# A change to a kernel

A Trainium2 kernel in raw Bass for eight cores. Each change is traced through the code before it is run; then its result is given, and at the end why.

## The inputs

From the reference program:

~~~python
D_MODEL = 1024
BATCH = 8
SEQ = 2048
DEPTH = 2
CHUNK = 64
N_MIXERS = 2
N_LAYERS_A = (DEPTH + 1) // 2
N_LAYERS_B = DEPTH // 2
RMS_EPS = 1e-6
GLA_HEADS = 4
KEY_DIM = D_MODEL // 2
VALUE_DIM = D_MODEL
HEAD_K = KEY_DIM // GLA_HEADS
HEAD_V = VALUE_DIM // GLA_HEADS
GATE_RANK = 16
GATE_NORMALIZER = 16.0
PROJ_A = 2 * KEY_DIM + 2 * VALUE_DIM + GATE_RANK
SPLITS_A = (KEY_DIM, 2 * KEY_DIM, 2 * KEY_DIM + VALUE_DIM, 2 * KEY_DIM + 2 * VALUE_DIM)
CONV_DIM = D_MODEL
CONV_WIDTH = 3
D_FF = 2816
FFN_CONV_WIDTH = 3
kernel_name = 'hybrid_gla_shortconv_convffn_trunk'
def setup_inputs(seed: int = 0) -> dict:
    key = jax.random.key(seed)
    ks = jax.random.split(key, 20)
    nrm = jax.random.normal
    f32 = jnp.float32
    d = D_MODEL
    return {
        'x': nrm(ks[0], (BATCH, SEQ, d), f32),
        'a_norm': 1.0 + 0.05 * nrm(ks[1], (N_LAYERS_A, d), f32),
        'a_w_in': nrm(ks[2], (N_LAYERS_A, d, PROJ_A), f32) * d ** -0.5,
        'a_w_gate_up': nrm(ks[3], (N_LAYERS_A, GATE_RANK, KEY_DIM), f32) * GATE_RANK ** -0.5,
        'a_b_gate': 0.1 * nrm(ks[4], (N_LAYERS_A, KEY_DIM), f32),
        'a_gn': 1.0 + 0.05 * nrm(ks[5], (N_LAYERS_A, VALUE_DIM), f32),
        'a_w_out': nrm(ks[6], (N_LAYERS_A, VALUE_DIM, d), f32) * VALUE_DIM ** -0.5,
        'b_norm': 1.0 + 0.05 * nrm(ks[7], (N_LAYERS_B, d), f32),
        'b_w_in': nrm(ks[8], (N_LAYERS_B, d, 3 * CONV_DIM), f32) * d ** -0.5,
        'b_conv': nrm(ks[9], (N_LAYERS_B, CONV_WIDTH, CONV_DIM), f32) * CONV_WIDTH ** -0.5,
        'b_w_out': nrm(ks[10], (N_LAYERS_B, CONV_DIM, d), f32) * CONV_DIM ** -0.5,
        'f_norm': 1.0 + 0.05 * nrm(ks[11], (DEPTH, d), f32),
        'f_w_up': nrm(ks[12], (DEPTH, d, 2 * D_FF), f32) * d ** -0.5,
        'f_conv': nrm(ks[13], (DEPTH, FFN_CONV_WIDTH, D_FF), f32) * FFN_CONV_WIDTH ** -0.5,
        'f_w_down': nrm(ks[14], (DEPTH, D_FF, d), f32) * D_FF ** -0.5,
        'final_norm': 1.0 + 0.05 * nrm(ks[15], (d,), f32),
    }
~~~

## The kernel

This version passes the check below. Parts that the changes do not touch are left out, as marked.

~~~python
import numpy as np
import concourse.bass as bass
import concourse.mybir as mybir
from concourse.bass_utils import run_bass_kernel_spmd
F32 = mybir.dt.float32
BF16 = mybir.dt.bfloat16
AF = mybir.ActivationFunctionType
ALU = mybir.AluOpType
D = 1024
T = 2048
NCORES = 8
KC = 8
DFF = 2816
NJ = 22
EPS = 1e-6
HEADS = 4
DK = 128
DV = 256
# ... lines 19 to 23 left out
for _name, _n in [("a_gn", 8), ("b_conv0", 8), ("b_conv1", 8), ("b_conv2", 8),
# ... lines 25 to 28 left out
NV = _c
NCONST = 128 + 128 + 2
GNORM = {"a_norm": 0, "f_norm0": 1, "b_norm": 2, "f_norm1": 3, "final_norm": 4}
NTT = T // 128
NXTM = 3
SEG = 512
A_WV, A_HA = 0, 0
A_RING, A_WQ, A_WK, A_WO = 16384, 16384, 24576, 32768
A_WR, A_XNA = 49152, 49152
A_XNB = 65536
A_S1 = 81920
A_S2, A_HB = 98560, 98560
ARENA = 129280
class Tok:
    __slots__ = ("sem", "val")
    def __init__(self, sem, val):
        self.sem = sem
        self.val = val
class Buf:
    __slots__ = ("name", "w", "r")
    def __init__(self, name=""):
        self.name = name
        self.w = None
        self.r = {}
    def inherit(self, old):
        for t in ([old.w] if old.w is not None else []) + list(old.r.values()):
            if t.sem not in self.r or self.r[t.sem].val < t.val:
                self.r[t.sem] = t
class Q:
# ... lines 58 to 64 left out
    def wait(self, tok):
        if tok is None:
            return
        if self.seen.get(tok.sem, 0) >= tok.val:
            return
        self.eng.wait_ge(tok.sem, tok.val)
        self.seen[tok.sem] = tok.val
    def deps(self, reads, writes):
        for b in reads:
            self.wait(b.w)
        for b in writes:
            if b.w is not None and not (self.is_pe and b.w.sem is self.sem):
                self.wait(b.w)
            for s, t in b.r.items():
                if s is self.sem:
                    continue
                self.wait(t)
    def done(self, ins, reads, writes):
        self.n += 1
        ins.then_inc(self.sem, 1)
# ... lines 85 to 91 left out
    def op(self, reads, writes, fn):
        self.deps(reads, writes)
        return self.done(fn(), reads, writes)
class DmaQ:
# ... lines 96 to 101 left out
    def wait(self, tok):
        if tok is None:
            return
        if self.seen.get(tok.sem, 0) >= tok.val:
            return
        self.eng.wait_ge(tok.sem, tok.val)
        self.seen[tok.sem] = tok.val
    def dma(self, out, in_, reads, writes, extra_waits=(), transpose=False):
        for t in extra_waits:
            self.wait(t)
        for b in reads:
            self.wait(b.w)
        for b in writes:
            self.wait(b.w)
            for t in b.r.values():
                self.wait(t)
        k = self.i % len(self.sems)
        self.i += 1
        self.cnt[k] += 16
        sem = self.sems[k]
        if transpose:
            self.eng.dma_start_transpose(out=out, in_=in_).then_inc(sem, 16)
        else:
            self.eng.dma_start(out=out, in_=in_).then_inc(sem, 16)
        tok = Tok(sem, self.cnt[k])
        for b in reads:
            b.r[sem] = tok
        for b in writes:
            b.w = tok
            b.r = {}
        return tok
# ... lines 133 to 135 left out
        self.buf = buf
# ... lines 137 to 166 left out
class Prog:
    def __init__(self):
# ... lines 169 to 172 left out
        self.vecs_d = dt("vecs", [128, NV], F32, kind="ExternalInput").ap()
        self.consts_d = dt("consts", [128, NCONST], F32, kind="ExternalInput").ap()
        self.gam_d = dt("gam", [5, D], F32, kind="ExternalInput").ap()
        self.a_w_in = dt("a_w_in", [D, PROJ_A], F32, kind="ExternalInput").ap()
        self.a_wgu = dt("a_wgu", [17, 512], F32, kind="ExternalInput").ap()
# ... lines 178 to 182 left out
        self.out = dt("out", [T, D], F32, kind="ExternalOutput").ap()
# ... lines 184 to 187 left out
        self.sp = DmaQ(nc, nc.sync, "sp", 24)
        self.spo = DmaQ(nc, nc.sync, "spo", NTT)
        self.pool = DmaQ(nc, nc.gpsimd, "pool", NSLOT)
        self.X = nc.alloc_sbuf_tensor("X", [128, NTT, D], F32)
        self.bX = [[Buf("X%d_%d" % (i, n)) for n in range(2)] for i in range(NTT)]
        self.vecs = nc.alloc_sbuf_tensor("vecs_sb", [128, NV], F32)
        self.consts = nc.alloc_sbuf_tensor("consts_sb", [128, NCONST], F32)
# ... lines 195 to 200 stand in the diff
        self.SS = nc.alloc_sbuf_tensor("ss", [128, NXTM], F32)
        self.RST = nc.alloc_sbuf_tensor("rst", [128, NXTM], F32)
        self.XTM = [nc.alloc_sbuf_tensor("xtm%d" % i, [128, D], BF16) for i in range(NXTM)]
        self.bSS = [Buf("ss") for _ in range(NXTM)]
        self.bRST = [Buf("rst") for _ in range(NXTM)]
        self.bXTM = [Buf("xtm") for _ in range(NXTM)]
        self.nnorm = 0
        self.DEC = nc.alloc_sbuf_tensor("dec", [128, HEADS, T // CH], F32)
        self.HAL = nc.alloc_sbuf_tensor("hal", [128, 4, 2], F32)
        self.bHAL = [Buf("hal") for _ in range(4)]
        self.base = nc.sbuf_base
        nc.alloc_sbuf_tensor("arena", [128, ARENA // 2], BF16)
        self.regions = []
        self.PS = nc.alloc_psum_tensor("PS", [128, 8, 512], F32)
        self.bPS = [Buf("ps%d" % i) for i in range(8)]
# ... lines 216 to 219 left out
        self.ident = self.consts[:, 0:128]
# ... lines 221 to 223 left out
    def at(self, name, off, shape, dtype, nbuf=1):
        self._uid = self._uid + 1
        size = int(np.prod(shape[1:])) * (4 if dtype == F32 else 2)
        assert off + size <= ARENA
        t = self.nc.alloc_sbuf_tensor_at("%s_u%d" % (name, self._uid), shape, dtype, offset=self.base + off)
        bufs = [Buf(name) for _ in range(nbuf)]
        for lo, hi, old in self.regions:
            if lo < off + size and off < hi:
                for o in old:
                    for n in bufs:
                        n.inherit(o)
        self.regions.append((off, off + size, bufs))
        return t, bufs
    _uid = 0
    def bank(self, n=1, of=None):
        best = min((of or (self.pairs if n > 1 else self.singles))[::n], key=lambda b: max(self.bank_age[b:b + n]))
        for b in range(best, best + n):
            self.bank_age[b] = self.bank_clock
            self.bank_clock += 1
        return best
    def vcol(self, name, j=0):
        c = VC[name] + j
        return self.vecs[:, c:c + 1]
    def barrier(self):
        qs = [self.pe, self.act, self.dve]
        for q in qs:
            for p in qs + [self.gp]:
                if p is not q and p.n > 0:
                    q.wait(Tok(p.sem, p.n))
    def evac_alt(self, idx):
        return self.act if idx % 2 == 0 else self.dve
    def copy_on(self, q, out, in_, reads, writes):
        if q is self.act:
            return q.op(reads, writes, lambda: self.nc.scalar.copy(out, in_))
        return q.op(reads, writes, lambda: self.nc.vector.tensor_copy(out, in_))
    def load_gamma(self, name):
        g = GNORM[name] % 2
        self.sp.dma(self.GB[g][:], self.gam_d[GNORM[name]:GNORM[name] + 1, :].to_broadcast([128, D]),
                    [], [self.bGB[g]])
    def build(self):
# ... lines 264 to 272 stand in the diff
        self.load_gamma("f_norm1")
        self.sconv(lambda i: self.norm_tile("f_norm1", i))
        self.load_gamma("final_norm")
        self.ffn(1, [], self.final_tile)
        for t in self.out_toks:
            self.sp.wait(t)
        for t in self.out_toks[-1:]:
            self.pe.wait(t)
    def xn(self, kc, t, n=4):
        return self.XN[t // 8][:, kc, (t % 8) * 128:(t % 8 + n) * 128]
    def rstd_tile(self, i):
        nc = self.nc
        s = self.nnorm % NXTM
# ... lines 286 to 305 stand in the diff
        s = self.rstd_tile(i)
        ov = self.out.rearrange("(i p) d -> i p d", p=128)
        self.dve.op(self.bX[i] + [self.bRST[s], self.bGB[g]], self.bX[i], lambda: nc.vector.scalar_tensor_tensor(
            self.X[:, i, :], self.X[:, i, :], self.RST[:, s:s + 1], self.GB[g][:], ALU.mult, ALU.mult))
# ... lines 310 to 316 stand in the diff
        nc = self.nc
        rd = list(by)
        for k in range(nk):
            rd += w[k].buf
        for n in range(2):
            b = self.bank()
            def mmd():
                ins = None
                for k in range(nk):
                    ins = nc.tensor.matmul(self.PS[:, b, :], Y[:, k, yi * 128:(yi + 1) * 128],
                                           w[k].ap[:, n * 512:(n + 1) * 512],
                                           start=(k == 0), stop=(k == nk - 1))
                return ins
            self.pe.op(rd, [self.bPS[b]], mmd)
            xs = self.X[:, i, n * 512:(n + 1) * 512]
            self.dve.op([self.bPS[b], self.bX[i][n]], [self.bX[i][n]],
                        lambda: nc.vector.tensor_tensor(xs, xs, self.PS[:, b, :], ALU.add))
    def ffn(self, l, left, next_tile):
        nc = self.nc
        groups = [(0, 8), (8, 7), (15, 7)]
        wup = self.f_w_up[l].rearrange("(kc p) c -> p kc c", p=128)
        wdn = self.f_w_down[l].rearrange("(j p) c -> j p c", p=128)
        cw = lambda tap, j: self.vcol("f_conv%d%d" % (l, tap), j)
        HAL, bHAL = self.HAL, self.bHAL
        H = [None, None]
        bH = [None, None]
        G, A, bG, bA = [None, None], [None, None], [None, None], [None, None]
# ... lines 344 to 353 stand in the diff
        first = True
        for (g0, gn) in groups:
            jj = 0
            while jj < gn:
                nb = min(4, gn - jj)
                j0 = g0 + jj
                self.ring.align()
                pieces = [2, 2] if first and left else [nb]
                wg, wu = {}, {}
                o = 0
                for p in pieces:
                    g = self.ring.load(wup[:, :, (j0 + o) * 128:(j0 + o + p) * 128], 128, [KC, p * 128])
                    u = self.ring.load(wup[:, :, DFF + (j0 + o) * 128:DFF + (j0 + o + p) * 128], 128, [KC, p * 128])
                    for q in range(p):
                        wg[o + q], wu[o + q] = (g, q), (u, q)
                    o += p
                for hh in range(2):
                    for jb in range(nb):
                        j = j0 + jb
                        s = unit % 2
                        unit += 1
                        if hh == 1 and first:
                            while left:
                                left.pop(0)()
                            first = False
                            self.attention_done()
                            H[1], bH[1] = self.at("ffn_h", A_HB, [128, 8, 1024], BF16, 8)
                        pb = self.bank(2)
                        pu = self.bank(2)
                        def mm(w, bank0):
                            blk, q = w
                            ins = None
                            for kc in range(KC):
                                for t in range(2):
                                    ins = nc.tensor.matmul(
                                        self.PS[:, bank0 + t, :], blk.ap[:, kc, q * 128:(q + 1) * 128],
                                        self.xn(kc, hh * 8 + t * 4), start=(kc == 0), stop=(kc == KC - 1))
                            return ins
                        rxn = self.bXN[hh * 8:hh * 8 + 8]
                        psg = self.PS[:, pb:pb + 2, :]
# ... lines 394 to 404 stand in the diff
                        self.act.op(bg, [bA[s]], lambda: nc.scalar.activation(a[:], psg, AF.Copy, scale=cw(2, j)))
                        self.act.op(bg, [bG[s]], lambda: nc.scalar.copy(gb[:, 2:2 + 1024], psg))
                        if hh == 0:
                            self.dve.op([], [bG[s]], lambda: nc.vector.memset(gb[:, 0:2], 0.0))
                            self.act.op([bG[s]], [bHAL[jb]], lambda: nc.scalar.copy(HAL[:, jb, :], gb[:, 1024:1026]))
                        else:
                            self.act.op([bHAL[jb]], [bG[s]], lambda: nc.scalar.copy(gb[:, 0:2], HAL[:, jb, :]))
                        self.dve.op([bG[s], bA[s]], [bA[s]], lambda: nc.vector.scalar_tensor_tensor(
# ... lines 413 to 421 stand in the diff
            last = g0 == groups[-1][0]
            for i in range(NTT):
                self.proj_tile(H[i // 8], [bH[i // 8][k] for k in range(gn)], wd, gn, i, i % 8)
                if last and i >= 1:
                    next_tile(i - 1)
            if last:
                next_tile(NTT - 1)
    def sconv(self, next_tile):
        nc = self.nc
        Y, bY = [], []
        for hh, off in ((0, A_HA), (1, A_HB)):
            t, bufs = self.at("sc_y", off, [128, KC, 1024], BF16, KC * 2)
            Y.append(t)
            bY.append(bufs)
        Cs, bC, A, bA, Bs, bB, Zb, bZ = [], [], [], [], [], [], [], []
        for i in range(2):
            for (ts, bs, off, n) in ((Cs, bC, 0, 512), (A, bA, 4096, 512), (Bs, bB, 8192, 512), (Zb, bZ, 12288, 514)):
                t, (bf,) = self.at("sc_s", A_S1 + off + i * (2048 if n == 512 else 2080), [128, n], F32)
                ts.append(t)
                bs.append(bf)
        win = self.b_w_in.rearrange("(kc p) c -> p kc c", p=128)
        wout = self.b_w_out.rearrange("(j p) c -> j p c", p=128)
        cw = lambda tap, j: self.vcol("b_conv%d" % tap, j)
        NB = 2
        for j0 in range(0, KC, NB):
# ... lines 447 to 449 left out
            for jb in range(NB):
                j = j0 + jb
                for tt in range(4):
                    s = tt % 2
                    pb = [self.bank() for _ in range(3)]
                    def mm(w, bank):
                        ins = None
                        for kc in range(KC):
                            ins = nc.tensor.matmul(self.PS[:, bank, :], w.ap[:, kc, jb * 128:(jb + 1) * 128],
                                                   self.xn(kc, tt * 4), start=(kc == 0), stop=(kc == KC - 1))
                        return ins
# ... lines 461 to 470 left out
                    self.dve.op([bC[s], self.bPS[pb[2]]], [bZ[s]], lambda: nc.vector.tensor_tensor(
                        Zb[s][:, 2:514], Cs[s][:], self.PS[:, pb[2], :], ALU.mult))
                    self.act.op([bZ[s]], [bA[s]], lambda: nc.scalar.activation(
                        A[s][:], Zb[s][:, 2:514], AF.Copy, scale=cw(2, j)))
                    self.dve.op([bZ[s], bA[s]], [bA[s]], lambda: nc.vector.scalar_tensor_tensor(
                        A[s][:], Zb[s][:, 1:513], cw(1, j), A[s][:], ALU.mult, ALU.add))
                    self.dve.op([bZ[s], bA[s]], [bA[s]], lambda: nc.vector.scalar_tensor_tensor(
                        A[s][:], Zb[s][:, 0:512], cw(0, j), A[s][:], ALU.mult, ALU.add))
                    self.dve.op([bA[s], bB[s]], [bY[tt // 2][j * 2 + tt % 2]], lambda: nc.vector.tensor_tensor(
                        Y[tt // 2][:, j, tt % 2 * 512:(tt % 2 + 1) * 512], A[s][:], Bs[s][:], ALU.mult))
        self.ring.align()
        wo = [self.ring.load(wout[kc], 128, [D]) for kc in range(KC)]
        for i in range(NTT):
            self.proj_tile(Y[i // 8], [bY[i // 8][k * 2 + i // 4 % 2] for k in range(KC)], wo, KC, i, i % 8)
            if i >= 1:
                next_tile(i - 1)
        next_tile(NTT - 1)
    def gla_start(self):
        nc = self.nc
# ... lines 490 to 505 stand in the diff
        self.Wq, self.bWq = self.at("wq", A_WQ, [128, KC, 512], BF16)
        self.Wk, self.bWk = self.at("wk", A_WK, [128, KC, 512], BF16)
        self.Wv, self.bWv = self.at("wv", A_WV, [128, 2, KC, 512], BF16, 2)
        self.Wr, self.bWr = self.at("wr", A_WR, [128, 2, KC, 512], BF16, 2)
        self.Wo, self.bWo = self.at("wo", A_WO, [128, KC, D], BF16, KC)
        o = A_S1
        self.SP, self.bSP = self.at("gl_sp", o, [128, 2, 512], F32, 2)
        o += 4096
        self.GL, (self.bGL,) = self.at("gl_gl", o, [32, SEG], BF16)
        self.WGU, (self.bWGU,) = self.at("gl_wgu", o + 1024, [32, 512], BF16)
        self.Wg, (self.bWg,) = self.at("gl_wg", o + 2048, [128, KC, 16], BF16)
        o += 2304
        self.KD, self.bKD = self.at("gl_kd", o, [128, 2, 512], BF16, 2)
        self.V, self.bV = self.at("gl_v", o + 2048, [128, 2, 1024], BF16, 4)
        self.SB, self.bSB = self.at("gl_sb", o + 6144, [128, 2, HEADS, DV], BF16, 4)
        o = A_S2
        self.QT, self.bQT = self.at("gl_qt", o, [128, 2, HEADS, SEG], BF16, 2 * HEADS)
        self.SR, self.bSR = self.at("gl_sr", o + 8192, [128, KC, SEG], BF16, KC)
        self.S, self.bS = self.at("gl_s", o + 16384, [128, 2, HEADS, DV], F32, 2 * HEADS)
# ... lines 525 to 557 stand in the diff
        ps = self.PS[:, b, :]
        def mm():
            ins = None
            for kc in range(KC):
                ins = nc.tensor.matmul(out(ps), w(kc), rhs_tile(kc), start=(kc == 0), stop=(kc == KC - 1))
            return ins
        self.pe.op(bw, [self.bPS[b]], mm)
        consume(ps, self.bPS[b])
    def seg_xn(self, sg):
        t = 8 + sg % 2 * 4
        return (lambda kc: self.xn(kc, t)), self.bXN[t:t + 4]
    def g_gate(self, sg):
        nc = self.nc
        rhs, bx = self.seg_xn(sg)
        self.dense(lambda kc: self.Wg[:, kc, :], bx + [self.bWg], rhs, lambda ps: ps[0:16, :], 512,
                   lambda ps, bp: self.act.op([bp], [self.bGL], lambda: nc.scalar.copy(self.GL[0:16, :], ps[0:16, :])))
    def g_q(self, sg, j):
        nc = self.nc
        rhs, bx = self.seg_xn(sg)
        self.dense(lambda kc: self.Wq[:, kc, j * 128:(j + 1) * 128], bx + self.bWq, rhs, lambda ps: ps, 512,
                   lambda ps, bp: self.act.op([bp], [self.bQT[sg % 2 * HEADS + j]], lambda: nc.scalar.activation(
                       self.QT[:, sg % 2, j, :], ps, AF.Copy, scale=float(DK) ** -0.5)))
    def g_r(self, sg, j):
        nc = self.nc
# ... lines 582 to 589 stand in the diff
        s = g % 2
        i = g % 4
        self.pe.op([self.bGL, self.bWGU], [self.bPS[b]], lambda: nc.tensor.matmul(
# ... lines 593 to 599 stand in the diff
        s = g % 2
        b2 = self.bank()
        self.pe.op([self.bSP[s], self.bconst], [self.bPS[b2]], lambda: nc.tensor.matmul(
            self.PS[:, b2, :], self.M1, self.SP[:, s, :], start=True, stop=True))
        b3 = self.bank()
        def mmt():
            ins = None
            for h in range(HEADS):
                ins = nc.tensor.matmul(self.PS[:, b3, h * 2:h * 2 + 2], self.SP[:, s, h * 128:(h + 1) * 128],
                                       self.M2, start=True, stop=True)
            return ins
        self.pe.op([self.bSP[s], self.bconst], [self.bPS[b3]], mmt)
        self.act.op([self.bPS[b2]], [self.bSP[s]], lambda: nc.scalar.activation(self.SP[:, s, :], self.PS[:, b2, :], AF.Exp))
        self.act.op([self.bPS[b3]], [self.bDEC[g]], lambda: nc.scalar.activation(
            self.DEC[:, :, 2 * g:2 * g + 2], self.PS[:, b3, 0:8].rearrange("p (h c) -> p h c", c=2), AF.Exp))
# ... lines 615 to 628 left out
    def g_update(self, g, hp):
        nc = self.nc
        s = g % 2
        def mmu():
            ins = None
            for h in (2 * hp, 2 * hp + 1):
                for c in range(2):
                    p = slice(c * 64, c * 64 + 64)
                    ins = nc.tensor.matmul(self.PS[:, 4 + c, (h % 2) * 256:(h % 2 + 1) * 256],
                                           self.KD[p, s, h * 128:(h + 1) * 128],
                                           self.V[p, s, h * 256:(h + 1) * 256], start=True, stop=True)
            return ins
        self.pe.op([self.bKD[s], self.bV[s * 2 + hp]], [self.bPS[4], self.bPS[5]], mmu)
        for c in range(2):
            for h in (2 * hp, 2 * hp + 1):
                self.dve.op([self.bS[(1 - c) * HEADS + h], self.bDEC[g], self.bPS[4 + c]], [self.bS[c * HEADS + h]],
                            lambda: nc.vector.scalar_tensor_tensor(
                                self.S[:, c, h, :], self.S[:, 1 - c, h, :], self.DEC[:, h, 2 * g + c:2 * g + c + 1],
                                self.PS[:, 4 + c, (h % 2) * 256:(h % 2 + 1) * 256], ALU.mult, ALU.add))
            hs = slice(2 * hp, 2 * hp + 2)
            self.copy_on(self.act, self.SB[:, c, hs, :], self.S[:, c, hs, :],
                         self.bS[c * HEADS + 2 * hp:c * HEADS + 2 * hp + 2], [self.bSB[c * 2 + hp]])
    def g_read(self, g):
        nc = self.nc
        q = g // 4 % 2
        i = g % 4
        for c in range(2):
            def mmo():
                ins = None
                for j in range(KC):
                    h, hv = j // 2, j % 2
                    ins = nc.tensor.matmul(self.PS[:, 6 + c, j * 64:(j + 1) * 64],
                                           self.SB[:, c, h, hv * 128:(hv + 1) * 128],
                                           self.QT[:, q, h, i * 128 + c * 64:i * 128 + c * 64 + 64], start=True, stop=True)
                return ins
            self.pe.op(self.bSB[c * 2:c * 2 + 2] + self.bQT[q * HEADS:(q + 1) * HEADS], [self.bPS[6 + c]], mmo)
        self.act.op([self.bPS[6], self.bPS[7]], [self.bOF[g % 2]], lambda: nc.scalar.activation(
            self.OF[:, g % 2].rearrange("p j (c t) -> p c j t", c=2),
            self.PS[:, 6:8, :].rearrange("p c (j t) -> p c j t", t=64), AF.Square))
    def g_stats(self, g):
        nc = self.nc
        b = self.bank()
        osq = self.OF[:, g % 2].rearrange("p (h v) t -> p v h t", v=2)
# ... lines 672 to 678 stand in the diff
        i = g % 4
        for c in range(2):
# ... lines 681 to 743 stand in the diff
                self.g_stats(g - 2)
            if i >= 1:
                self.g_update(g - 1, 0)
# ... lines 747 to 768 stand in the diff
        t, bufs = self.at("wring", A_RING, [128, NSLOT * 1024], BF16, 1)
        rb = [Buf("ring%d" % i) for i in range(NSLOT)]
        for i in range(4):
            rb[i].inherit(self.bWq[0])
            rb[4 + i].inherit(self.bWk[0])
        self.ring = Ring(self.pool, NSLOT, t, rb)
# ... lines 775 to 785 stand in the diff
                for o in self.bWo:
                    self.ring.bufs[i].inherit(o)
            self.pairs = tuple(range(8))
            self.singles = tuple(range(8))
def _chunkcols(v):
    v = np.asarray(v, dtype=np.float32)
    return np.ascontiguousarray(v.reshape(-1, 128).T)
# ... lines 793 to 844 left out
~~~

## The check

Each version is built for the chip and then run in the instruction-level simulator with its race detector on. The run must end, and the outputs must be finite and agree with the reference within bounds. A version can fail by a data race, a semaphore race, a deadlock, NaN or inf, wrong values, a read of memory that it has not written, or a refusal by the build. The simulator fills memory that was never written with NaN and refuses most reads of bytes that still belong to an earlier tile.

## Change 1, to the kernel above

~~~diff
--- before.py
+++ after.py
@@ -195,6 +195,8 @@
         self.identb = nc.alloc_sbuf_tensor("identb", [128, 128], BF16)
         self.onesV = nc.alloc_sbuf_tensor("onesV", [128, 128], BF16)
         self.bconst = Buf("const")
+        self.bvecs = Buf("vecs")
+        self.bones = Buf("ones")
         self.cst = nc.alloc_sbuf_tensor("cst", [128, 2], F32)
         self.GB = [nc.alloc_sbuf_tensor("gamma%d" % i, [128, D], F32) for i in range(2)]
         self.bGB = [Buf("gb0"), Buf("gb1")]
@@ -264,9 +266,11 @@
         nc = self.nc
         self.out_toks = []
         self.gla_start()
-        for sg in range(T // SEG):
+        self.gla_first()
+        self.gla_scan(0, 8)
+        for sg in (2, 3):
             self.gla_project(sg)
-            self.gla_scan(sg)
+            self.gla_scan(4 * sg, 4)
         left = self.gla_end()
         self.load_gamma("b_norm")
         self.ffn(0, left, lambda i: self.norm_tile("b_norm", i))
@@ -286,20 +290,35 @@
         self.nnorm += 1
         self.act.op(self.bX[i], [self.bXTM[s], self.bSS[s]], lambda: nc.scalar.activation(
             self.XTM[s][:], self.X[:, i, :], AF.Square, accum_out=self.SS[:, s:s + 1]))
-        self.act.op([self.bSS[s], self.bconst], [self.bRST[s]], lambda: nc.scalar.activation(
+        self.act.op([self.bSS[s], self.bones], [self.bRST[s]], lambda: nc.scalar.activation(
             self.RST[:, s:s + 1], self.SS[:, s:s + 1], AF.Ln, bias=self.cst[:, 0:1], scale=1.0 / D))
         self.act.op([self.bRST[s]], [self.bRST[s]], lambda: nc.scalar.activation(
             self.RST[:, s:s + 1], self.RST[:, s:s + 1], AF.Exp, scale=-0.5))
         return s
-    def norm_tile(self, gname, i):
+    def norm_tile(self, gname, i, by_pe=False):
         nc = self.nc
         g = GNORM[gname] % 2
         s = self.rstd_tile(i)
         self.dve.op(self.bX[i] + [self.bRST[s], self.bGB[g]], [self.bXTM[s]], lambda: nc.vector.scalar_tensor_tensor(
             self.XTM[s][:], self.X[:, i, :], self.RST[:, s:s + 1], self.GB[g][:], ALU.mult, ALU.mult))
         t = i if gname != "a_norm" else 8 + i % 8
+        if by_pe:
+            return s, t
         self.sp.dma(self.XN[t // 8][:, :, t % 8 * 128:(t % 8 + 1) * 128], self.XTM[s][:],
                     [self.bXTM[s]], [self.bXN[t]], transpose=True)
+    def turn_pe(self, st):
+        nc = self.nc
+        s, t = st
+        b = self.bank()
+        pt = self.PS[:, b, :].bitcast(BF16).rearrange("p (k t) -> p k t", t=128)
+        def tr():
+            ins = None
+            for kc in range(KC):
+                ins = nc.tensor.transpose(pt[:, kc, :], self.XTM[s][:, kc * 128:(kc + 1) * 128], self.identb[:])
+            return ins
+        self.pe.op([self.bXTM[s], self.bones], [self.bPS[b]], tr)
+        self.copy_on(self.evac_alt(t), self.XN[t // 8][:, :, t % 8 * 128:(t % 8 + 1) * 128], pt,
+                     [self.bPS[b]], [self.bXN[t]])
     def final_tile(self, i):
         nc = self.nc
         g = GNORM["final_norm"] % 2
@@ -310,7 +329,7 @@
         self.out_toks.append(self.spo.dma(ov[i], self.X[:, i, :], self.bX[i], []))
     def rstd_from_psum(self, out, ps, bps, bout):
         nc = self.nc
-        self.act.op(bps + [self.bconst], [bout],
+        self.act.op(bps + [self.bones], [bout],
                     lambda: nc.scalar.activation(out, ps, AF.Ln, bias=self.cst[:, 0:1]))
         self.act.op([bout], [bout], lambda: nc.scalar.activation(out, out, AF.Exp, scale=-0.5))
     def proj_tile(self, Y, by, w, nk, i, yi):
@@ -344,10 +363,9 @@
         def scratch(s):
             G[s], (bG[s],) = self.at("ffn_g", A_S1 + s * 8224, [128, 2 + 1024], F32)
             A[s], (bA[s],) = self.at("ffn_a", A_S1 + s * 8224 + 4128, [128, 1024], F32)
-        def pump(n):
-            for _ in range(n):
-                if left:
-                    left.pop(0)()
+        def pump():
+            if left:
+                left.pop(0)()
         H[0], bH[0] = self.at("ffn_h", A_HA, [128, 8, 1024], BF16, 8)
         scratch(0)
         unit = 0
@@ -394,11 +412,7 @@
                         psu = self.PS[:, pu:pu + 2, :]
                         bg = [self.bPS[pb], self.bPS[pb + 1]]
                         bu = [self.bPS[pu], self.bPS[pu + 1]]
-                        part = -(-len(left) // (2 * (nb - jb))) if first else 0
                         self.pe.op(rxn + wg[jb][0].buf, bg, lambda: mm(wg[jb], pb))
-                        pump(part)
-                        self.pe.op(rxn + wu[jb][0].buf, bu, lambda: mm(wu[jb], pu))
-                        pump(part)
                         if G[s] is None:
                             scratch(s)
                         a, gb = A[s], G[s]
@@ -413,9 +427,12 @@
                             a[:], gb[:, 1:1025], cw(1, j), a[:], ALU.mult, ALU.add))
                         self.dve.op([bG[s], bA[s]], [bA[s]], lambda: nc.vector.scalar_tensor_tensor(
                             a[:], gb[:, 0:1024], cw(0, j), a[:], ALU.mult, ALU.add))
+                        pump()
+                        self.pe.op(rxn + wu[jb][0].buf, bu, lambda: mm(wu[jb], pu))
                         self.act.op([bA[s]], [bA[s]], lambda: nc.scalar.activation(a[:], a[:], AF.Silu))
                         self.dve.op([bA[s]] + bu, [bH[hh][jj + jb]], lambda: nc.vector.tensor_tensor(
                             H[hh][:, jj + jb, :], a[:], psu, ALU.mult))
+                        pump()
                 jj += nb
             self.ring.align()
             wd = [self.ring.load(wdn[g0 + k], 128, [D]) for k in range(gn)]
@@ -490,16 +507,15 @@
         xv = self.x.rearrange("(i p) d -> i p d", p=128)
         win = self.a_w_in.rearrange("(kc p) c -> p kc c", p=128)
         wout = self.a_w_out.rearrange("(j p) c -> j p c", p=128)
-        for i in range(4):
+        self.dve.op([], [self.bones], lambda: nc.vector.memset(self.cst[:, 0:1], EPS))
+        self.dve.op([], [self.bones], lambda: nc.vector.memset(self.cst[:, 1:2], 1.0))
+        self.dve.op([], [self.bones], lambda: nc.vector.memset(self.onesV[:], 1.0 / DV))
+        self.sp.dma(self.X[:, 0, :], xv[0], [], self.bX[0])
+        self.load_gamma("a_norm")
+        self.sp.dma(self.consts[:], self.consts_d, [], [self.bconst])
+        for i in range(1, 4):
             self.sp.dma(self.X[:, i, :], xv[i], [], self.bX[i])
-            if i == 0:
-                self.load_gamma("a_norm")
-                self.sp.dma(self.consts[:], self.consts_d, [], [self.bconst])
-                self.sp.dma(self.vecs[:], self.vecs_d, [], [self.bconst])
-        self.dve.op([], [self.bconst], lambda: nc.vector.memset(self.onesV[:], 1.0 / DV))
-        self.dve.op([], [self.bconst], lambda: nc.vector.memset(self.cst[:, 0:1], EPS))
-        self.dve.op([], [self.bconst], lambda: nc.vector.memset(self.cst[:, 1:2], 1.0))
-        self.dve.op([self.bconst], [self.bconst], lambda: nc.vector.tensor_copy(self.identb[:], self.ident))
+        self.dve.op([self.bconst], [self.bones], lambda: nc.vector.tensor_copy(self.identb[:], self.ident))
         XNB, bXNB = self.at("xnb", A_XNB, [128, KC, 1024], BF16, 8)
         self.XN = [None, XNB]
         self.bXN = [None] * 8 + bXNB
@@ -525,33 +541,90 @@
         self.RS, (self.bRS,) = self.at("gl_rs", o + 24576, [128, HEADS, 128], F32)
         self.OF, self.bOF = self.at("gl_of", o + 26624, [128, 2, KC, 128], BF16, 2)
         self.bDEC = [Buf("dec") for _ in range(NTT)]
+        sr = self.X[:, 14:16, :].rearrange("p i d -> p (i d)").bitcast(BF16).rearrange("p (j t) -> p j t", t=SEG)
+        self.SRs = [self.SR, sr, self.SR, self.SR]
+        bsr = [Buf("sr1") for _ in range(KC)]
+        self.bSRs = [self.bSR, bsr, self.bSR, self.bSR]
         self.dve.op([], [self.bWGU], lambda: nc.vector.memset(self.WGU[:], 0.0))
+        self.pool.dma(self.WGU[0:17, :], self.a_wgu, [], [self.bWGU])
+        self.pool.dma(self.Wg[:], win[:, :, 3072:3088], [], [self.bWg])
+        self.pool.dma(self.Wq[:], win[:, :, 0:512], [], self.bWq)
+        self.pool.wait(self.bX[3][0].w)
         self.dve.op([], [self.bGL], lambda: nc.vector.memset(self.GL[:], 0.0))
         self.dve.op([], [self.bGL], lambda: nc.vector.memset(self.GL[0:17, :], 1.0))
-        self.dve.op([], self.bS, lambda: nc.vector.memset(self.S[:], 0.0))
-        self.pool.dma(self.WGU[0:17, :], self.a_wgu, [], [self.bWGU])
-        self.pool.dma(self.Wg[:], win[:, :, 3072:3088], [], [self.bWg])
-        self.pool.wait(self.bX[2][0].w)
-        self.pool.dma(self.Wq[:], win[:, :, 0:512], [], self.bWq)
-        for h in range(2):
-            self.pool.dma(self.Wr[:, h], win[:, :, 2048 + h * 512:2560 + h * 512], [], [self.bWr[h]])
+        self.pool.dma(self.Wr[:, 0], win[:, :, 2048:2560], [], [self.bWr[0]])
+        for i in range(4, 8):
+            self.sp.dma(self.X[:, i, :], xv[i], [], self.bX[i])
+        self.sp.dma(self.vecs[:], self.vecs_d, [], [self.bvecs])
+        self.pool.wait(self.bX[6][0].w)
+        self.pool.dma(self.Wr[:, 1], win[:, :, 2560:3072], [], [self.bWr[1]])
         self.pool.dma(self.Wk[:], win[:, :, 512:1024], [], self.bWk)
         for h in range(2):
             self.pool.dma(self.Wv[:, h], win[:, :, 1024 + h * 512:1536 + h * 512], [], [self.bWv[h]])
-        self.late_wo = [lambda k=k: self.dve.op(
-            self.bX[8 + k] + [self.bconst], [self.bWo[k]], lambda: nc.vector.tensor_scalar(
-                self.Wo[:, k, :], self.X[:, 8 + k, :], self.vcol("a_gn", k), None, ALU.mult))
-            for k in range(KC)]
-        self.late_x = lambda: [self.sp.dma(self.X[:, i, :], xv[i], [], self.bX[i]) for i in range(8, NTT)]
+        self.sp.wait(self.bWk[0].w)
+        place = [8, 9, 10, 11, 12, 13, 8, 9]
+        def fold(k):
+            self.dve.op(self.bX[place[k]] + [self.bvecs], [self.bWo[k]], lambda: nc.vector.tensor_scalar(
+                self.Wo[:, k, :], self.X[:, place[k], :], self.vcol("a_gn", k), None, ALU.mult))
+        def stage(k):
+            self.sp.dma(self.X[:, place[k], :], wout[k], [], self.bX[place[k]])
+        def x_in(tiles):
+            for i in tiles:
+                self.sp.dma(self.X[:, i, :], xv[i], [], self.bX[i])
+        def x_last():
+            for i in (14, 15):
+                for o in bsr:
+                    for n in range(2):
+                        self.bX[i][n].inherit(o)
+            x_in((14, 15))
+        self.x_last = x_last
+        for k in range(6):
+            stage(k)
+        def late_wo():
+            for k in range(6):
+                fold(k)
+                if k < 2:
+                    stage(k + 6)
+            x_in((10, 11, 12, 13))
+            fold(6)
+            fold(7)
+            x_in((8, 9))
+        self.late_wo = late_wo
         self.wo = [WBlock(self.Wo[:, k, :], [self.bWo[k]], None) for k in range(KC)]
+    def gla_first(self):
+        st = [self.norm_tile("a_norm", i, True) for i in range(3)]
+        self.turn_pe(st[0])
+        st.append(self.norm_tile("a_norm", 3, True))
+        for i in range(1, 4):
+            self.turn_pe(st[i])
+        self.g_gate(0)
+        self.g_softplus(0)
+        self.g_q(0, 0)
+        self.g_q(0, 1)
+        self.g_softplus(1)
+        self.g_decay(0)
+        self.g_q(0, 2)
+        self.g_q(0, 3)
+        self.g_decay(1)
+        st = [self.norm_tile("a_norm", i, True) for i in range(4, 7)]
+        self.g_r(0, 0)
+        self.turn_pe(st[0])
+        st.append(self.norm_tile("a_norm", 7, True))
+        self.g_r(0, 1)
+        self.turn_pe(st[1])
+        self.g_r(0, 2)
+        self.turn_pe(st[2])
+        self.g_r(0, 3)
+        self.turn_pe(st[3])
+        for j in range(HEADS):
+            self.g_q(1, j)
+        for j in range(4):
+            self.g_r(1, j)
+        for sg in range(2):
+            for j in range(4, KC):
+                self.g_r(sg, j)
+        self.dve.op([], self.bS, lambda: self.nc.vector.memset(self.S[:], 0.0))
         self.singles = (0, 1, 2, 3)
-        for i in range(4):
-            self.norm_tile("a_norm", i)
-        self.sp.wait(self.bWk[0].w)
-        for k in range(KC):
-            self.sp.dma(self.X[:, 8 + k, :], wout[k], [], self.bX[8 + k])
-        for i in range(4, 8):
-            self.sp.dma(self.X[:, i, :], xv[i], [], self.bX[i])
     def dense(self, w, bw, rhs_tile, out, n, consume):
         nc = self.nc
         b = self.bank()
@@ -582,8 +655,8 @@
         rhs, bx = self.seg_xn(sg)
         self.dense(lambda kc: self.Wr[:, j // 4, kc, j % 4 * 128:(j % 4 + 1) * 128], bx + [self.bWr[j // 4]], rhs,
                    lambda ps: ps, 512,
-                   lambda ps, bp: self.act.op([bp], [self.bSR[j]], lambda: nc.scalar.activation(
-                       self.SR[:, j, :], ps, AF.Silu)))
+                   lambda ps, bp: self.act.op([bp], [self.bSRs[sg][j]], lambda: nc.scalar.activation(
+                       self.SRs[sg][:, j, :], ps, AF.Silu)))
     def g_softplus(self, g):
         nc = self.nc
         b = self.bank()
@@ -593,7 +666,7 @@
             self.PS[:, b, :], self.GL[:, i * 128:(i + 1) * 128], self.WGU[:, :], start=True, stop=True))
         self.act.op([self.bPS[b]], [self.bSP[s]], lambda: nc.scalar.activation(
             self.SP[:, s, :], self.PS[:, b, :], AF.Exp, scale=-1.0))
-        self.act.op([self.bSP[s], self.bconst], [self.bSP[s]], lambda: nc.scalar.activation(
+        self.act.op([self.bSP[s], self.bones], [self.bSP[s]], lambda: nc.scalar.activation(
             self.SP[:, s, :], self.SP[:, s, :], AF.Ln, bias=self.cst[:, 1:2]))
     def g_decay(self, g):
         nc = self.nc
@@ -672,7 +745,7 @@
         def mmn():
             nc.tensor.matmul(self.PS[:, b, :], self.onesV[:], osq[:, 0], start=True, stop=False)
             return nc.tensor.matmul(self.PS[:, b, :], self.onesV[:], osq[:, 1], start=False, stop=True)
-        self.pe.op([self.bOF[g % 2], self.bconst], [self.bPS[b]], mmn)
+        self.pe.op([self.bOF[g % 2], self.bones], [self.bPS[b]], mmn)
         self.rstd_from_psum(self.RS[:].rearrange("p h t -> p (h t)"), self.PS[:, b, :], [self.bPS[b]], self.bRS)
     def g_gated(self, g):
         nc = self.nc
@@ -681,63 +754,50 @@
             o = self.PS[:, 6 + c, :].rearrange("p (h v t) -> p h v t", h=HEADS, v=2)
             rs = self.RS[:, :, c * 64:(c + 1) * 64].unsqueeze(2).broadcast_to([128, HEADS, 2, 64])
             self.dve.op([self.bRS, self.bPS[6 + c]], [self.bPS[6 + c]], lambda: nc.vector.tensor_tensor(o, o, rs, ALU.mult))
-        self.dve.op([self.bPS[6], self.bPS[7]] + self.bSR, [self.bOF[g % 2]], lambda: nc.vector.tensor_tensor(
+        self.dve.op([self.bPS[6], self.bPS[7]] + self.bSRs[g // 4], [self.bOF[g % 2]], lambda: nc.vector.tensor_tensor(
             self.OF[:, g % 2].rearrange("p j (c t) -> p c j t", c=2),
             self.PS[:, 6:8, :].rearrange("p c (j t) -> p c j t", t=64),
-            self.SR[:, :, i * 128:(i + 1) * 128].rearrange("p j (c t) -> p c j t", c=2), ALU.mult))
+            self.SRs[g // 4][:, :, i * 128:(i + 1) * 128].rearrange("p j (c t) -> p c j t", c=2), ALU.mult))
     def g_out(self, g):
         self.proj_tile(self.OF[:, g % 2], [self.bOF[g % 2]], self.wo, KC, g, 0)
     def gla_project(self, sg):
         g = 4 * sg - 1
-        tail = g >= 0
-        norm = sg >= 1 and sg < 3
-        n0 = 4 * sg + 4
         self.g_gate(sg)
-        if tail:
-            self.g_stats(g - 1)
-            self.g_update(g, 0)
-        if norm:
-            self.norm_tile("a_norm", n0)
+        self.g_stats(g - 1)
+        self.g_update(g, 0)
         self.g_softplus(4 * sg)
         self.g_q(sg, 0)
-        if tail:
-            self.g_gated(g - 1)
-            self.g_update(g, 1)
-        if norm:
-            self.norm_tile("a_norm", n0 + 1)
+        self.g_gated(g - 1)
+        self.g_update(g, 1)
         self.g_q(sg, 1)
         self.g_softplus(4 * sg + 1)
-        if tail:
-            self.g_out(g - 1)
-            self.g_read(g)
-        if norm:
-            self.norm_tile("a_norm", n0 + 2)
+        self.g_out(g - 1)
+        self.g_read(g)
         self.g_q(sg, 2)
         self.g_decay(4 * sg)
-        if tail:
-            self.g_stats(g)
-        if norm:
-            self.norm_tile("a_norm", n0 + 3)
+        self.g_stats(g)
         self.g_q(sg, 3)
-        if tail:
-            self.g_gated(g)
+        self.g_gated(g)
         for j in range(KC):
             self.g_r(sg, j)
-            if j == 2 and tail:
+            if j == 2:
                 self.g_out(g)
-    def gla_scan(self, sg):
-        for i in range(4):
-            g = 4 * sg + i
-            if sg == 0 and i >= 2:
-                self.norm_tile("a_norm", 2 * i)
-                self.norm_tile("a_norm", 2 * i + 1)
-            if sg == 3:
-                if i == 0:
-                    XNA, bXNA = self.at("xna", A_XNA, [128, KC, 1024], BF16, 8)
-                    self.XN[0] = XNA
-                    self.bXN = bXNA + self.bXN[8:]
-                self.norm_tile("f_norm0", 2 * i)
-            if 1 <= i < 3:
+            if j == 4:
+                self.g_decay(4 * sg + 1)
+        if sg == 2:
+            self.x_last()
+    def gla_scan(self, g0, n):
+        norms = {2: [10], 3: [11], 4: [8], 5: [9], 8: [12], 9: [13], 10: [14], 11: [15]}
+        for g in range(g0, g0 + n):
+            i = g - g0
+            if g == 12:
+                XNA, bXNA = self.at("xna", A_XNA, [128, KC, 1024], BF16, 8)
+                self.XN[0] = XNA
+                self.bXN = bXNA + self.bXN[8:]
+            if g == 3:
+                self.g_gate(1)
+            ahead = 1 <= i < n - 1
+            if ahead:
                 self.g_softplus(g + 1)
             self.g_k(g)
             if i >= 2:
@@ -747,22 +807,24 @@
             self.g_v(g, 0)
             if i >= 2:
                 self.g_gated(g - 2)
-            if sg == 3:
-                self.norm_tile("f_norm0", 2 * i + 1)
             if i >= 1:
                 self.g_update(g - 1, 1)
+            for t in norms.get(g, []):
+                self.norm_tile("a_norm", t)
+            if g >= 12:
+                self.norm_tile("f_norm0", 2 * i)
             self.g_v(g, 1)
-            if i < 3:
+            if ahead:
                 self.g_decay(g + 1)
-            if sg == 0 and i == 1:
-                for f in self.late_wo:
-                    f()
-                self.late_x()
+            if g == 1:
+                self.late_wo()
             if i >= 2:
                 self.g_out(g - 2)
             if i >= 1:
                 self.g_read(g - 1)
-            if sg == 2 and i == 0:
+            if g >= 12:
+                self.norm_tile("f_norm0", 2 * i + 1)
+            if g == 8:
                 self.load_gamma("f_norm0")
     def gla_end(self):
         g = NTT - 1
@@ -775,11 +837,15 @@
         self.pairs = (0, 1, 2, 3)
         self.singles = (4, 5)
         def n(i):
-            return lambda: self.norm_tile("f_norm0", i)
-        return [lambda: self.g_stats(g - 1), lambda: self.g_update(g, 0), n(8), lambda: self.g_gated(g - 1),
-                lambda: self.g_update(g, 1), n(9), lambda: self.g_out(g - 1), lambda: self.g_read(g), n(10),
-                n(11), lambda: self.g_stats(g), lambda: self.g_gated(g), lambda: self.g_out(g),
-                n(12), n(13), n(14), n(15)]
+            self.norm_tile("f_norm0", i)
+        return [lambda: (self.g_stats(g - 1), self.g_update(g, 0)),
+                lambda: (self.g_gated(g - 1), self.g_update(g, 1), n(8)),
+                lambda: (self.g_out(g - 1), self.g_read(g), n(9)),
+                lambda: (self.g_stats(g), n(10)),
+                lambda: (self.g_gated(g), n(11)),
+                lambda: (self.g_out(g), n(12)),
+                lambda: (n(13), n(14)),
+                lambda: n(15)]
     def attention_done(self):
         if self.pairs != tuple(range(8)):
             for i in range(8, NSLOT):
~~~

### Trace

**1. Hunks in order.**
- Adds `bvecs` and `bones`. `cst`, `onesV` and `identb` move under `bones`.
- `build`: `gla_first`, `gla_scan(0, 8)`, then `gla_project`/`gla_scan` for sg 2 and 3.
- `norm_tile(..., by_pe)` and `turn_pe`: eight bf16 transposes into one bank, copied to XN.
- `ffn`: `pump()` runs one item, and both calls now stand after the writes of `a` and `gb`.
- `gla_start`: reordered loads; SR of segment 1 placed in X tiles 14 and 15; weights staged through X tiles 8 to 13.
- `gla_first`: segments 0 and 1 get q and r early.
- `g_r`, `g_gated`: use `SRs`.
- `gla_project`, `gla_scan`: new placing of norms, softplus, decay.
- `gla_end`: 17 callables grouped into 8.

**2. Constants.** Are `cst` and `identb` written before use? Three memsets and the `identb` copy are DVE ops on `bones`; its final `w` is the copy's token, and the copy waits for `bconst`. ACT and PE wait on that token. `vecs` is waited on by DVE in `fold`. The ACT reads of `cw(...)` in `ffn` name no `bvecs`, but ACT has waited since on DVE tokens of S written after the folds. Ordered.

**3. `turn_pe`.** Its output is 8 × 128 × 2 = 2048 bytes, one bank, unit step with even runs, which the PSUM page of the Trainium skill allows for 2-byte transposes. Slots of XTM: tiles 0, 1, 2 take 0, 1, 2; tile 3 takes 0 after `turn_pe(st[0])` has recorded its read. Tiles 4, 5, 6 take 1, 2, 0; tile 7 takes 1 after its turn. No slot is reused early.

**4. The `sp` semaphores.** There are 24, and `dma` does not wait for a slot's earlier use. Indices: X0 0, gamma 1, consts 2, X1 to X3 3–5, X4 to X7 6–9, vecs 10, stages 11–16, stages 6 and 7 at 17–18, X10 to X13 19–22, X8 and X9 23–24. Index 24 shares a semaphore with X0. SP has already waited for the fold of tile 8, which DVE issued after consuming X0. Indices 25–28 share with gamma, consts, X1 and X2, likewise consumed. Indices 29–35 share with X3 to X7, vecs and stage 0, consumed too. No two in-flight transfers share one here.

**5. SR in X14/X15.** 2 × 1024 fp32 is 4096 bf16, that is 8 × 512. `g_gated(6)` and `g_gated(7)` both precede `x_last()` in `gla_project(2)`, and `x_last` inherits `bsr` into both halves of each tile. The reload waits for those readers.

**6. Scan norms, g = 2.** `norm_tile` puts tile 10 at t = 8 + 10 % 8 = 10. Tile 2 also lives at t = 10. The order in the loop is `self.g_v(g, 0)`, then `self.norm_tile("a_norm", t)`, then `self.g_v(g, 1)`. The transposing DMA waits for the readers so far; the second V half then waits for the new writer and takes tile 10's data. g = 3 repeats this with tile 11. At g = 4 and 5, tiles 8 and 9 land at t = 8 and 9, already finished. The body of `g_v` is left out, but V has only two slots by g % 2 and one buffer per half, so half 1 has to be projected from XN at that point. That gives finite wrong V for heads 2 and 3 of tiles 2 and 3. Tracked by buffers, so no race comes of it.

**7. GL, SP, decay.** `g_softplus(3)` runs at g = 2, before `g_gate(1)` at g = 3, which precedes `g_softplus(4)`. Ahead calls cover 2 to 7; for segment 2, project does 8 and 9 and the scan does 10 and 11. SP slot 0 is rewritten at g = 1, after `g_k(0)`. Complete.

**8. Arena bytes at the start of `ffn(0)`, relative to A_S1.**
- SP 0–4096, GL/WGU/Wg up to 6400.
- KD 6400–8448, slot 1 at 7424–8448.
- V 8448–12544, SB 12544–16640.
- `scratch(0)`: G[0] 0–4104, A[0] 4128–8224.
- `scratch(1)`: G[1] 8224–12328, A[1] 12352–16448.

So A[0] covers KD slot 1 from 7424 to 8224, and A[1] covers most of SB.

**9. Who still needs KD slot 1?** `left[0]` is `(self.g_stats(g - 1), self.g_update(g, 0))` with g = 15, so s = 1. It reads `self.KD[p, s, h * 128:(h + 1) * 128]` for heads 0 and 1, bytes 7424–7936. Before the change, 17 items gave part = ceil(17/8) = 3; two pumps in unit 0 issued both updates of tile 15 before the first write of `a`. In unit 1, part = ceil(11/6) = 2 issued `g_out(14)` and `g_read(15)` before `scratch(1)`.

**10. The new order, unit 0.** `mm(wg)`; ACT writes `a[:]` with the Copy activation; DVE updates `a[:]` twice; only then `pump()`. Does any dependency protect KD? `scratch(0)` inherited earlier KD accesses only; the later `g_update(15, 0)` waits on `bKD[1].w`, `bV[2].w` and banks 4 and 5, never on `bA[0]`. The stats output is in bank 4 or 5 and is read by ACT's Ln, issued after ACT's first write of `a`, so PE may be ordered after that ACT write through the bank. The K data is then already overwritten.

**11. DVE against PE.** Is PE's KD read ordered against the two DVE writes `a[:], gb[:, 1:1025]...` and `a[:], gb[:, 0:1024]...`? The Ln waits for the stats matmul and not for those DVE ops. Bank 4/5 DVE readers come from earlier `g_update` calls. Nothing printed makes PE wait for the two `a` tokens, and DVE waits for ACT and not for this PE read. The Silu, which rewrites `a`, is issued after the update and waits for `bA`, not for that PE op. Engines have independent streams joined only by semaphores, so the accesses to bytes 7424–7936 are unordered.

**12. Unit 1.** s = 1 calls `scratch(1)` and writes A[1]. Its first pump is `left[2]`: `g_out(14)`, then `g_read(15)`, which reads SB at 12544–16640. It waits for `bSB` writers only; the DVE rewrites of A[1] are again not waited for. Same fault on a second buffer. Both updates stand in unit 0's two pumps, so V slot 1 is not touched by G[1] before its read is issued.

**13. Remaining places.** Eight pumps over four units empty the eight items, so `attention_done` finds nothing left. Units use banks 0–3 while the items use 4–7. Tiles 8 to 15 are normed before hh = 1.

**14. Weighing.** Two faults stand. The V half of tiles 2 and 3 is stale-position data and would surface only in the output comparison. The moved pump lets ACT and DVE write A[0] over KD slot 1 that PE still has to read, with no wait between DVE and PE; the race detector should stop there first. Garbage bits read as bf16 could also give NaN, but the unordered access is met at the same place. Forecast: a data race in the first FFN unit.

Verdict before the run: it fails with a data race (chance of passing: 3 in 100).

### Result

The version read memory that it had not written, or went out of bounds.

~~~text
RuntimeError: Attempt to read data for sbuf tensor gl_kd_u11_67 (id: 32) accessed memory that's potentially conflicting with
  - ffn_a_u23_3269 (line 230, 
~~~

## Trying a fix

Steps 9 and 10 found it: gl_kd_u11_67 is KD, read by g_update(15, ...), and ffn_a_u23_3269 is A[0]; the message is cut after "line 230". The repair must issue both updates before scratch(0) inherits, and take step 6's norms behind g_v(g, 1).

~~~diff
--- before.py
+++ after.py
@@ -368,4 +368,6 @@
                 left.pop(0)()
         H[0], bH[0] = self.at("ffn_h", A_HA, [128, 8, 1024], BF16, 8)
+        pump()
+        pump()
         scratch(0)
         unit = 0
@@ -810,9 +812,9 @@
             if i >= 1:
                 self.g_update(g - 1, 1)
-            for t in norms.get(g, []):
-                self.norm_tile("a_norm", t)
             if g >= 12:
                 self.norm_tile("f_norm0", 2 * i)
             self.g_v(g, 1)
+            for t in norms.get(g, []):
+                self.norm_tile("a_norm", t)
             if ahead:
                 self.g_decay(g + 1)
~~~

A[0] now inherits the KD reads of both updates, and unit 0's first pump issues g_read(15) before scratch(1), so A[1] inherits the SB reads. Tiles 10 and 11 enter XN after the last V read of tiles 2 and 3. No bytes or DMAs are added, and six items remain for eight pumps. The left-out g_k and g_v bodies, and semaphore reuse in the reordered loads, are the remaining risk; a pass is likely. Chance of passing: 84 in 100.

The patched version passed the check.

The pass confirms that with two `pump()` calls before `scratch(0)` the refused KD read is gone; the patched version was not run on a chip. The patch cures the fault: A[0] inherits those reads. Issuing both updates before `scratch(0)` is one repair and not, as the try's "must" says, the only one: the passing kernel issued them after `scratch(0)` and before the write of `a`. The move of the norms was not tested alone, and it rests on a guess at the left-out body of `g_v`. The printed code shows no other place to mend.

## Why change 1 failed

The deciding rule comes from the stated check: most reads of bytes that belong to another tile are refused, here this matmul's read of KD. `at` inherits only accesses recorded before it is called, so a read issued later gets no wait from the new buffer.

In the passing kernel both `pump(part)` calls of unit 0 (3 items each) came before the write of `a`. Each update ends in an SB copy on ACT, which waits through DVE for PE's read, so ACT could not write A[0] first.

A chip would be harmed: the code lets convolution scratch replace K before PE reads it.

The trace in hindsight. Steps 8 to 10 reached the right pair of tiles. Step 14 went wrong: "the race detector should stop there first". Step 10 had already shown "The K data is then already overwritten", though it wrote only "may be ordered". `g_update` writes banks 4 and 5, the stats bank is one of them, and ACT's Ln reads it after ACT's write of `a`. The overwrite thus comes first on every schedule. The refused read should have ranked first. The race with DVE is not settled by the message. Step 11 also goes too far in calling all accesses to bytes 7424–7936 unordered: the ACT write of `a` comes before PE's read, as said, and the Silu comes after it. The update's SB copy stands before the Silu in ACT's queue and waits through DVE for that read. Only the two DVE writes are left without an order.

Step 12's second case, A[1] over SB, follows from the code but was not run alone. In the patched version `g_read(15)` is issued in unit 0, before `scratch(1)`, so A[1] inherits that read. Step 12's "It waits for `bSB` writers only" is too narrow: `g_read` also names `bQT` and writes `bPS[6 + c]`. None of those waits covers the DVE updates of A[1], so the step's conclusion stands.

Step 6's fault is likely but not proved, since `g_v`'s body is not printed and no run isolated it; the patched version has its norms after `self.g_v(g, 1)`.

To carry over. When deferred work is moved past the first write of scratch that overlaps its operands, compare byte ranges with each deferred read. If the overwrite is ordered before the read, forecast a refused stale read ahead of a possible race.
